# A change to a kernel

A Trainium2 kernel in raw Bass. Each change is traced through the code before it is run; then its result is given, and at the end why.

## The inputs

From the reference program:

~~~python
D_MODEL = 1024
BATCH = 1
SEQ = 512
DEPTH = 2
CHUNK = 64
Q_BLOCK = 128
DIFF_HEADS = 4
DIFF_QK_DIM = 64
DIFF_V_DIM = 2 * DIFF_QK_DIM
DIFF_QK_WIDTH = DIFF_HEADS * 2 * DIFF_QK_DIM
DIFF_WIDTH = DIFF_HEADS * DIFF_V_DIM
SSM_WIDTH = D_MODEL - DIFF_WIDTH
SSM_GROUP = 16
SSM_GROUPS = SSM_WIDTH // SSM_GROUP
SSM_STATE = 64
EVEN_IN = 2 * DIFF_QK_WIDTH + DIFF_WIDTH + SSM_WIDTH
FOX_HEAD_DIM = 64
FOX_HEADS = D_MODEL // FOX_HEAD_DIM
FOX_IN = 3 * D_MODEL + FOX_HEADS
D_FF = 4 * D_MODEL
ROPE_THETA = 10000.0
LN_EPS = 1e-5
RMS_EPS = 1e-6
DEEPNORM_ALPHA = (2 * DEPTH) ** 0.25
DEEPNORM_BETA = (8 * DEPTH) ** -0.25
N_EVEN = (DEPTH + 1) // 2
N_ODD = DEPTH // 2
kernel_name = "hybrid_diffattn_s5_fox_deepnorm"
~~~

The reference program's inputs, by name, type and shape:

~~~text
x: float32 [1, 512, 1024]
ab_w_in: float32 [1, 1024, 2048]
ab_lambda: float32 [1, 4, 64]
ab_subln_g: float32 [1, 4, 128]
ssm_a_re: float32 [1, 32, 64]
ssm_a_im: float32 [1, 32, 64]
ssm_log_dt: float32 [1, 32]
ssm_b_re: float32 [1, 32, 64, 16]
ssm_b_im: float32 [1, 32, 64, 16]
ssm_c_re: float32 [1, 32, 16, 64]
ssm_c_im: float32 [1, 32, 16, 64]
ssm_d: float32 [1, 512]
ssm_glu_w: float32 [1, 512, 512]
ssm_glu_b: float32 [1, 512]
ab_w_out: float32 [1, 1024, 1024]
fox_w_in: float32 [1, 1024, 3088]
fox_b_f: float32 [1, 16]
fox_w_out: float32 [1, 1024, 1024]
ln1_g: float32 [2, 1024]
ln1_b: float32 [2, 1024]
ffn_w1: float32 [2, 1024, 4096]
ffn_w2: float32 [2, 4096, 1024]
ln2_g: float32 [2, 1024]
ln2_b: float32 [2, 1024]
~~~

## The kernel

This version passes the check below. Parts that the changes do not touch are left out, as marked.

~~~python
import math
from contextlib import ExitStack
import numpy as np
import concourse.bass as bass
from concourse import mybir
F32 = mybir.dt.float32
F32R = mybir.dt.float32r
BF16 = mybir.dt.bfloat16
I32 = mybir.dt.int32
ALU = mybir.AluOpType
ACT = mybir.ActivationFunctionType
AX = mybir.AxisListType
P = 128
D = 1024
S = 512
KB = D // P
TT = S // P
D_FF = 4 * D
SLAB_K = 4
COLS = 512
HEADS_STAGE = 8
DH = 64
ALPHA = 4.0 ** 0.25
LN_EPS = 1e-5
RMS_EPS = 1e-6
LAM_INIT = 0.8 - 0.6 * math.exp(-0.3 * 0)
NEG = -1.0e30
GROUPS = 32
GCH = 16
NSTATE = 64
L = 8
NCH = S // L
GB = 8
NB = GROUPS // GB
KD = 2 * L - 1
C_ID, C_SW64, C_SW32, C_TRI, C_MASK0, C_MASK1, C_CC, C_SS, C_SGN = 0, 128, 256, 384, 896, 1024, 1152, 1664, 2176
# ... lines 37 to 72 stand in the diff
    if isinstance(r, int):
        if value + per * r > 0:
            eng.wait_ge(sem, value + per * r)
    else:
        eng.wait_ge(sem, r * per + value)
def trunk(nc, t):
    with ExitStack() as ctx:
        def sb(name, shape, dt=F32):
            return ctx.enter_context(nc.sbuf_tensor(name, shape, dt))
        def sem(name):
            return ctx.enter_context(nc.semaphore(name))
# ... lines 84 to 94 left out
        hid_hi = sb("hid_hi", [P, 4, S], F32R)
        hid_lo = sb("hid_lo", [P, 4, S], F32R)
        resid = sb("resid", [P, TT, D])
        acc = sb("acc", [P, TT, D])
# ... lines 99 to 102 left out
        stats = sb("stats", [P, TT, 12])
        mv = sb("mv", [P, TT, 2])
        lns = sb("lns", [P, 5, TT])
# ... lines 106 to 133 left out
        lam = view(13376, 8)
        rms = view(13384, 5, TT)
# ... lines 136 to 141 left out
        ln_row = view(15232, 2, D)
# ... lines 143 to 152 left out
        def bank_set(g):
            return banks[4 * (g % 2):4 * (g % 2) + 4]
# ... lines 155 to 157 left out
        pe_event = sem("pe_event")
        const_in, x_in = sem("const_in"), sem("x_in")
# ... lines 160 to 163 left out
        evac_dve = sem("evac_dve")
        act_hi_done = sem("act_hi_done")
        act_ready = sem("act_ready")
# ... lines 167 to 170 left out
        dve_step = sem("dve_step")
# ... lines 172 to 178 stand in the diff
        ln_split = sem("ln_split")
# ... lines 180 to 193 stand in the diff
# ... lines 194 to 220 left out
        pow_r = resf[:, 512:800].rearrange("p (g e) -> p g e", g=GROUPS)
        pow_i = resf[:, 800:1088].rearrange("p (g e) -> p g e", g=GROUPS)
# ... lines 223 to 225 left out
        slot = resf[:, 2048:2688].rearrange("p (i g) -> p i g", g=GROUPS)
        slot_i = resf[:, 2048 + 19 * 32:2048 + 20 * 32].bitcast(I32)
        prev_r = resf[:, 2688:2944].rearrange("p (g e) -> p g e", g=GROUPS)
        prev_i = resf[:, 2944:3200].rearrange("p (g e) -> p g e", g=GROUPS)
# ... lines 230 to 233 left out
        ssm_in, bc_in, u_ready, u8_in, ss_sin_in, ss_sin, ss_par = (
            sem("ss_" + n) for n in ("in", "bc", "u", "u8", "sini", "sin", "par"))
        ss_f, ss_tr, ss_bst, ss_ca, ss_ph, ss_k, ss_kc = (sem("ss_" + n) for n in ("f", "tr", "bst", "ca", "ph", "k", "kc"))
        ss_s, ss_sc, ss_sw, ss_scan, ss_yw, ss_x, ss_y, ss_out = (
# ... lines 238 to 240 left out
        glu_in, glu_y, glu_hi, glu_rhs, glu_sig, glu_full, glu_act = (
            sem("glu_" + n) for n in ("in", "y", "hi", "rhs", "sig", "full", "act"))
        stem_hi, u_out, y_out = sem("stem_hi"), sem("u_out"), sem("y_out")
        block = ctx.enter_context(nc.Block())
# ... lines 245 to 258 stand in the diff
                return w_src(t["fox_w_in"], kh, part * D + half * COLS)
            j = n - SL_OUT1
            return w_src(t["fox_w_out"], j % 2, (j // 2) * COLS)
        def ssm_sp(sp):
# ... lines 263 to 270 left out
            for h in range(2):
                gs = slice(HG * h, HG * (h + 1))
                sp.wait_ge(ss_kc, 4 * h + 4)
                sp.dma_start(t["k_scratch"][:, gs, (L - 1) * GCH:], k_sb[0:GCH, gs, :]).then_inc(k_out[h], 16)
                sp.wait_ge(k_out[h], 16)
# ... lines 276 to 283 stand in the diff
                sp.wait_ge(y_out, 16 * (b + 1))
                for g in range(GB):
# ... lines 286 to 291 stand in the diff
                wait(sp, slab_hi_ready, n - 1, r, per)
                wait(sp, slab_lo_ready, n - 1, r, per)
                sp.dma_start(slab_raw[:, n % 2, :, :], src).then_inc(slab_landed[n % 2], 16)
# ... lines 295 to 307 left out
            for kb in range(2):
                sp.dma_start(xt[:, 4 * kb:4 * kb + 4, :], t["xt"][:, 4 * kb:4 * kb + 4, :]).then_inc(xt_in[kb], 16)
# ... lines 310 to 312 left out
            slab(2, slab_source(2))
            slab(3, slab_source(3))
            sp.dma_start(consth_f, t["const"][:, C_MASK0:C_CC]).then_inc(const_in, 16)
# ... lines 316 to 327 stand in the diff
            slab(SL_L1 + 1, slab_source(SL_L1 + 1))
            sp.dma_start(gate_w[:, :, :], t["fox_w_in"].rearrange("(k p) n -> p k n", p=P)[:, :, 3 * D:3 * D + 16]).then_inc(gate_in, 16)
            def decay_rows(half):
                hs = slice(8 * half, 8 * half + 8)
                sp.dma_start(q_all[DH:DH + 1, :, :], fcum[hs, 0, :]).then_inc(decay_in, 16)
                sp.dma_start(k_all[DH + 1:DH + 2, :, :], fcum[hs, 1, :]).then_inc(decay_in, 16)
# ... lines 334 to 340 left out
            for n in range(SL_L1 + 8, SL_MLP1):
                slab(n, slab_source(n))
            with sp.Fori(0, 3) as r:
# ... lines 344 to 350 stand in the diff
        def _(pe):
            mm = nc.tensor.matmul
            def three(out, a_hi, a_lo, b_hi, b_lo, first, last):
# ... lines 354 to 359 left out
            def weights_left(g, n, kh, nk, r=0, a=None, out_set=None):
                slab_wait(n, r)
                a_hi, a_lo = a or (act_hi, act_lo)
                for c in range(4):
                    for k in range(SLAB_K):
                        cs = slice(c * P, (c + 1) * P)
# ... lines 366 to 372 left out
            def weights_right(g, n, kh, nk, a, base, r=0):
                slab_wait(n, r)
                a_hi, a_lo = a
                for tt in range(TT):
                    for k in range(SLAB_K):
                        ts = slice(tt * P, (tt + 1) * P)
                        ins = three(bank_set(g)[tt][:, :], a_hi[:, base + k, ts], a_lo[:, base + k, ts],
                                    slab_hi[:, n % 2, k, :], slab_lo[:, n % 2, k, :],
                                    kh == 0 and k == 0, kh == nk - 1 and k == SLAB_K - 1)
                    if kh == nk - 1:
                        ins.then_inc(pe_event, 1)
                if kh < nk - 1:
                    ins.then_inc(pe_event, 1)
# ... lines 386 to 504 left out
            for b in range(NB):
                if b + 1 < NB:
                    swap_states(b + 1)
                if b % 2 == 0:
                    pe.wait_ge(t_in[b // 2], 16 * L)
                pe.wait_ge(ss_x, b + 1)
                for g in range(b * GB, (b + 1) * GB):
                    col = (g - b * GB) * NCH
                    out = banks[4 + b][:, col:col + NCH]
                    mm(out, t_mat[:, g, :], u8[:, g, :], start=True, stop=False)
# ... lines 515 to 533 stand in the diff
                            ins.then_inc(ln_psum, 1)
            def mlp(g0, n0, r, d0, h0, ready):
                for c in range(2):
                    g, n, rr = g0 + 3 * c, n0 + 4 * c, r
                    dv = d0 + 8 * c
                    wait(pe, evac_dve, dv - 4, rr, 16)
                    for kh in range(2):
                        if isinstance(r, int) and r == 0 and c == 0:
                            pe.wait_ge(act_ready, ready + 4 * kh)
                        weights_left(g, n + kh, kh, 2, rr)
                    wait(pe, evac_dve, dv, rr, 16)
                    slab_wait(n + 2, rr)
                    for half in range(2):
                        if half:
                            wait(pe, relu_done, h0 + 4 * c + 4, rr, 8)
                            slab_wait(n + 3, rr)
                        for k in range(SLAB_K):
                            if half == 0:
                                wait(pe, hid_ready, h0 + 4 * c + k + 1, rr, 8)
                            for tt in range(TT):
                                ts = slice(tt * P, (tt + 1) * P)
                                ins = three(bank_set(g + 1 + half)[tt][:, :], hid_hi[:, k, ts], hid_lo[:, k, ts],
                                            slab_hi[:, (n + 2 + half) % 2, k, :], slab_lo[:, (n + 2 + half) % 2, k, :],
                                            k == 0, k == SLAB_K - 1)
                                if k == SLAB_K - 1:
                                    ins.then_inc(pe_event, 1)
# ... lines 560 to 624 left out
            for half in range(2):
                n0, g0 = SL_L1 + 6 * half, G_L1 + 3 * half
# ... lines 627 to 637 left out
                fox_pair_pe(half, 0, True, False)
# ... lines 639 to 645 stand in the diff
                mlp(G_MLP1, SL_MLP1, r, EVAC_DVE_LN[2], 32, 44)
        class Steps:
            def __init__(self, eng, sem_):
                self.eng, self.sem, self.count, self.r, self.per = eng, sem_, 0, 0, 0
            def step(self, ins):
                self.count += 1
                ins.then_inc(self.sem, 1)
            def settle(self):
                wait(self.eng, self.sem, self.count, self.r, self.per)
            def pipelined(self, n, per_body, body):
                body(0, True, False)
                start = self.count
                with self.eng.Fori(1, n - 1) as r:
                    self.count, self.r, self.per = start - per_body, r, per_body
                    body(r, False, False)
                    assert self.count == start, self.count - start
                self.count, self.r, self.per = start + (n - 2) * per_body, 0, 0
                body(n - 1, False, True)
        @block.vector
        def _(dve):
            st = Steps(dve, dve_step)
            tt_, ts_, stt = nc.vector.tensor_tensor, nc.vector.tensor_scalar, nc.vector.scalar_tensor_tensor
            def split(n, r=0):
                wait(dve, slab_hi_ready, n + 1, r, 8)
                tt_(slab_lo[:, n % 2, :, :], slab_raw[:, n % 2, :, :], slab_hi[:, n % 2, :, :].bitcast(F32),
                    ALU.subtract).then_inc(slab_lo_ready, 1)
# ... lines 672 to 674 left out
            def do(ins):
                st.step(ins)
                st.settle()
# ... lines 678 to 748 left out
            def power_tables():
# ... lines 750 to 753 left out
                for n in (1, 2, 4):
                    t1 = flat1[:, 0:GROUPS * n].rearrange("p (g e) -> p g e", g=GROUPS)
                    t2 = flat2[:, 0:GROUPS * n].rearrange("p (g e) -> p g e", g=GROUPS)
                    br = pow_r[:, :, n:n + 1].broadcast_to([P, GROUPS, n])
                    bi = pow_i[:, :, n:n + 1].broadcast_to([P, GROUPS, n])
                    cmul(pow_r[:, :, n + 1:2 * n + 1], pow_i[:, :, n + 1:2 * n + 1],
# ... lines 760 to 767 stand in the diff
                for n in range(5):
                    cmul(cr[:, n + 1, :], ci[:, n + 1, :], cr[:, n, :], ci[:, n, :], cr[:, n, :], ci[:, n, :], sl[13], sl[14])
                for _ in range(2):
                    do(tt_(mag, mag, mag, ALU.mult))
                tt_(mag8, mag, mag, ALU.mult).then_inc(ss_par, 1)
            discretise_angles()
            for kb in range(2):
                ks = slice(4 * kb, 4 * kb + 4)
                dve.wait_ge(stem_hi, kb + 1)
# ... lines 777 to 784 stand in the diff
                nc.vector.tensor_copy(mask_h[m], consth_f[:, m, :]).then_inc(consth_ready, 1)
# ... lines 786 to 789 left out
            nc.vector.tensor_reduce(lam[:, 0:2], lam_pr[:, :, :], AX.X, ALU.add).then_inc(lam_sum, 1)
            dve.wait_ge(lam_exp, 1)
# ... lines 792 to 796 left out
            def rotary(g, j, dst):
                dve.wait_ge(rope_in, 16)
                for c in range(4):
                    dve.wait_ge(rot_swapped, 4 * j + c + 1)
                    st.step(tt_(rot_t[:, 0, :], rot_x[:, c, :], rot_c[:, 0, :], ALU.mult))
                    st.step(tt_(rot_t[:, 1, :], bank_set(g)[c][:, :], rot_c[:, 1, :], ALU.mult))
                    st.settle()
# ... lines 804 to 810 stand in the diff
            split(6)
# ... lines 812 to 817 stand in the diff
                st.step(stt(tmp, tmp, -0.5, x, ALU.mult, ALU.mult))
                st.settle()
                return stt(out, tmp, 1.5, y, ALU.add, ALU.mult)
            def diff_head(r, first, last):
# ... lines 822 to 842 left out
                def O_(i):
# ... lines 844 to 846 left out
                    st.settle()
# ... lines 848 to 858 stand in the diff
                def L_(k):
                    wait(dve, at_ns, k + 1, r, 1)
                    tt_(act_lo[:, bass.ds(r + k, 1), :], banks[7][:, :].unsqueeze(1),
                        act_hi[:, bass.ds(r + k, 1), :].bitcast(F32), ALU.subtract).then_inc(act_ready, 1)
# ... lines 863 to 878 left out
                if last:
# ... lines 880 to 886 stand in the diff
# ... lines 887 to 895 left out
            def entering_states(b):
                bs, n = slice(b * GB, (b + 1) * GB), NCH - 1
                if b:
                    dve.wait_ge(ss_x, b)
                dve.wait_ge(ss_scan, b + 1)
                dve.wait_ge(ss_yw, b + 1)
                st.step(tt_(work3[:, :, 0:n], y_buf[:, bs, 0:n], e_cos[:, bs, 0:n], ALU.mult))
                st.step(tt_(work4[:, :, 0:n], banks[b][:, :].rearrange("p (g c) -> p g c", g=GB)[:, :, 0:n],
# ... lines 904 to 910 stand in the diff
# ... lines 911 to 924 left out
            for b in range(4):
                dve.wait_ge(glu_hi, b + 1)
                tt_(hid_lo[:, b, :], y_t[:, b, :], hid_hi[:, b, :].bitcast(F32), ALU.subtract).then_inc(glu_rhs, 1)
            for b in range(4):
                dve.wait_ge(glu_sig, b + 1)
                dve.wait_ge(glu_act, max(b - 1, 0)) if b > 1 else None
                yv = y_t[:, b, :].rearrange("p (i c) -> p c i", i=L)
                sv = tmp_a[:, b % 2, :].rearrange("p (i c) -> p c i", i=L)
# ... lines 933 to 976 stand in the diff
                    for k in range(4):
                        wait(dve, relu_done, h0 + 4 * c + k + 1, r, 8)
                        tt_(tmp_b[:, k % 2, :], tmp_a[:, k % 2, :], tmp_a[:, k % 2, :], ALU.mult).then_inc(sq_done, 1)
                        wait(dve, sq_done, h0 + 4 * c + k + 1, r, 8)
                        wait(dve, hid_hi_done, h0 + 4 * c + k + 1, r, 8)
                        tt_(hid_lo[:, k, :], tmp_b[:, k % 2, :], hid_hi[:, k, :].bitcast(F32),
# ... lines 983 to 1002 stand in the diff
# ... lines 1003 to 1005 left out
            stt(logf[:, 1, :, :], logf[:, 0, :, :], -1.0, logf[:, 0, :, :], ALU.mult, ALU.max).then_inc(gate_z, 1)
            dve.wait_ge(gate_z, 3)
            stt(logf[:, 3, :, :], logf[:, 0, :, :], 0.0, logf[:, 2, :, :], ALU.min, ALU.subtract).then_inc(gate_log, 1)
# ... lines 1009 to 1050 left out
            for half in range(2):
                n0, g0 = SL_L1 + 6 * half, G_L1 + 3 * half
# ... lines 1053 to 1055 left out
                for c in range(4):
                    dve.wait_ge(pe_event, BANK_EVENT[g0 + 1, c])
                    st.step(nc.vector.tensor_copy(k_all[0:DH, 2 * c, :], bank_set(g0 + 1)[c][0:DH, :]))
                    nc.vector.tensor_copy(k_all[0:DH, 2 * c + 1, :], bank_set(g0 + 1)[c][DH:P, :]).then_inc(evac_k1, 1)
                split(n0 + 5)
                split(n0 + 6)
                split(n0 + 7)
# ... lines 1063 to 1078 stand in the diff
        @block.scalar
        def _(sc):
            act = nc.scalar.activation
            def split(n, r=0):
                if isinstance(r, int):
                    sc.wait_ge(slab_landed[n % 2], 16 * ((n + 8 * r) // 2 + 1))
                else:
                    wait(sc, slab_landed[n % 2], 16 * (n // 2 + 1), r, 64)
# ... lines 1087 to 1108 stand in the diff
                sc.wait_ge(pe_event, BANK_EVENT[G_Q, c])
                act(rot_x[:, c, :], bank_set(G_Q)[c][:, :], ACT.Copy, scale=DH ** -0.5).then_inc(rot_copied, 1)
            split(5)
            split(6)
            for c in range(4):
                sc.wait_ge(pe_event, BANK_EVENT[G_K, c])
                sc.wait_ge(rot_done, c + 1)
                act(rot_x[:, c, :], bank_set(G_K)[c][:, :], ACT.Copy).then_inc(rot_copied, 1)
# ... lines 1117 to 1125 left out
            def diff_head(r, first, last):
                def E_(i):
                    n = P * (i % TT + 1)
                    for m in range(2):
# ... lines 1130 to 1132 left out
                        act(e_buf[:, 2 * (i % 2) + m, 0:n], banks[2 * (i % 2) + m][:, 0:n], ACT.Exp,
                            bias=neg_max[:, col:col + 1], accum_out=z_sum[:, col:col + 1]).then_inc(at_e, 1)
                def Q_(i):
                    wait(sc, at_o, i + 1, r, 4)
# ... lines 1137 to 1147 stand in the diff
                if first:
                    E_(0)
                    E_(1)
# ... lines 1151 to 1165 stand in the diff
                            ACT.Copy).then_inc(ss_kc, 1)
# ... lines 1167 to 1184 left out
            for b in range(4):
                sc.wait_ge(glu_y, b + 1)
                act(hid_hi[:, b, :], y_t[:, b, :], ACT.Copy).then_inc(glu_hi, 1)
            for b in range(4):
                sc.wait_ge(pe_event, BANK_EVENT[G_GLU, b])
                if b > 1:
                    sc.wait_ge(glu_full, b - 1)
                act(tmp_a[:, b % 2, :], bank_set(G_GLU)[b][:, :], ACT.Sigmoid,
# ... lines 1193 to 1212 stand in the diff
                    for k in range(4):
                        m = h0 + 4 * c + k + 1
                        wait(sc, pe_event, BANK_EVENT[g, k], r, 2 * CHUNK_EVENTS)
                        wait(sc, sq_done, m - 2, r, 8)
                        wait(sc, hid_hi_done, m - 2, r, 8)
                        act(tmp_a[:, k % 2, :], bank_set(g)[k][:, :], ACT.Relu).then_inc(relu_done, 1)
# ... lines 1219 to 1233 stand in the diff
            sc.wait_ge(gate_z, 1)
            act(logf[:, 2, :, :], logf[:, 1, :, :], ACT.Exp, scale=-1.0).then_inc(gate_z, 1)
            sc.wait_ge(gate_z, 2)
            act(logf[:, 2, :, :], logf[:, 2, :, :], ACT.Ln, bias=1.0).then_inc(gate_z, 1)
            def fox_pair(half, r, first, last):
                u0 = 32 * half
                def H_(k):
                    wait(sc, fx_x, 4 * half + k + 1, r, 1)
                    hi, b0 = (hid_hi, 0) if half == 0 else (act_hi, 4)
# ... lines 1243 to 1253 left out
            for half in range(2):
                n0, g0 = SL_L1 + 6 * half, G_L1 + 3 * half
# ... lines 1256 to 1264 left out
                for i in range(TT):
                    sc.wait_ge(pe_event, BANK_EVENT[g0 + 2, i])
                    act(v_nat[:, i, :], bank_set(g0 + 2)[i][:, :], ACT.Copy).then_inc(evac_act, 1)
                split(n0 + 7)
                fox_pair(half, 0, True, False)
# ... lines 1270 to 1284 stand in the diff
            def q_slots(q_sem, used, per_used, rows, used0, r):
# ... lines 1286 to 1319 left out
            for h in range(2):
# ... lines 1321 to 1327 stand in the diff
                power_product(prev_r[:, gs, :], prev_i[:, gs, :], bb1[:, gs, :], bb2[:, gs, :],
                              f_half[h], f_scr).then_inc(ss_f, 1)
                pool.wait_ge(ss_f, h + 1)
# ... lines 1331 to 1340 stand in the diff
            q_slots(at_q, at_s, 4, DH, (0, 0), 3)
# ... lines 1342 to 1369 left out
            nc.gpsimd.memset(q_all[DH:DH + 2, :, :], 1.0).then_inc(ones_set, 1)
            nc.gpsimd.memset(k_all[DH:DH + 2, :, :], 1.0).then_inc(ones_set, 1)
            for half in range(2):
# ... lines 1373 to 1375 left out
                with pool.Fori(1, 4) as r:
                    q_slots(fx_q, fx_s, 8, DH + 2, (32 * half - 4, 32 * half), r)
# ... lines 1378 to 1383 stand in the diff
    i = np.arange(P)
# ... lines 1385 to 1434 left out
~~~

## The check

Each version is built for the chip and then run in the instruction-level simulator with its race detector on. The run must end, and the outputs must be finite and agree with the reference within bounds. A version can fail by a data race, a semaphore race, a deadlock, NaN or inf, wrong values, a read of memory that it has not written, or a refusal by the build. The simulator fills memory that was never written with NaN and refuses most reads of bytes that still belong to an earlier tile.

## Change 1, to the kernel above

~~~diff
--- before.py
+++ after.py
@@ -37,36 +37,30 @@
 C_N = 2177
 S_LNG, S_LNB, S_ARE, S_AIM, S_LDT, S_D, S_GLUB, S_BF = 0, 32, 64, 96, 128, 160, 164, 168
 S_N = 184
-SL_U, SL_Q, SL_K, SL_V, SL_GLU, SL_OUT0, SL_MLP0 = 0, 2, 4, 6, 8, 9, 13
+SL_U, SL_Q, SL_K, SL_V, SL_OUT0, SL_GLU, SL_MLP0 = 0, 2, 4, 6, 8, 9, 13
 SL_L1 = 45
 SL_OUT1, SL_MLP1, SL_END = 57, 61, 93
-def group_table():
-    groups = []
-    for s in (SL_U, SL_Q, SL_K, SL_V):
-        groups.append([s, s + 1])
-    groups.append([SL_GLU])
-    groups += [[SL_OUT0, SL_OUT0 + 1], [SL_OUT0 + 2, SL_OUT0 + 3]]
-    for c in range(8):
-        n = SL_MLP0 + 4 * c
-        groups += [[n, n + 1], [n + 2], [n + 3]]
-    for s in range(SL_L1, SL_OUT1, 2):
-        groups.append([s, s + 1])
-    groups += [[SL_OUT1, SL_OUT1 + 1], [SL_OUT1 + 2, SL_OUT1 + 3]]
-    for c in range(8):
-        n = SL_MLP1 + 4 * c
-        groups += [[n, n + 1], [n + 2], [n + 3]]
+G_U, G_Q, G_K, G_V, G_GLU, G_OUT0, G_MLP0, G_L1, G_OUT1, G_MLP1 = 0, 1, 2, 3, 4, 5, 7, 31, 37, 39
+def event_table():
+    order = [(g, 2 * g + kh, kh) for g in (G_U, G_Q, G_K, G_V) for kh in range(2)]
+    order += [(G_OUT0, SL_OUT0, 0), (G_GLU, SL_GLU, 1), (G_OUT0, SL_OUT0 + 2, 1)]
+    order += [(G_OUT0 + 1, SL_OUT0 + 3, 0), (G_OUT0 + 1, SL_OUT0 + 4, 1)]
+    for sl_mlp, g_mlp in ((SL_MLP0, G_MLP0), (SL_MLP1, G_MLP1)):
+        if sl_mlp == SL_MLP1:
+            order += [(G_L1 + j, SL_L1 + 2 * j + kh, kh) for j in range(8) for kh in range(2)]
+        for c in range(8):
+            n, g = sl_mlp + 4 * c, g_mlp + 3 * c
+            order += [(g, n, 0), (g, n + 1, 1), (g + 1, n + 2, 1), (g + 2, n + 3, 1)]
     slab_event, bank_event, e = {}, {}, 0
-    for g, slabs in enumerate(groups):
-        if len(slabs) == 2:
-            e += 1
-            slab_event[slabs[0]] = e
-        for t in range(4):
-            e += 1
-            bank_event[g, t] = e
-        slab_event[slabs[-1]] = e
-    return groups, slab_event, bank_event
-GROUP_SLABS, SLAB_EVENT, BANK_EVENT = group_table()
-G_U, G_Q, G_K, G_V, G_GLU, G_OUT0, G_MLP0, G_L1, G_OUT1, G_MLP1 = 0, 1, 2, 3, 4, 5, 7, 31, 37, 39
+    for g, n, ends in order:
+        if ends:
+            for t in range(4):
+                bank_event[g, t] = e + t + 1
+        e += 4 if ends else 1
+        slab_event[n] = e
+    assert sorted(slab_event) == list(range(SL_END))
+    return slab_event, bank_event
+SLAB_EVENT, BANK_EVENT = event_table()
 EVAC_DVE_LN = [8, 72, 80, 144]
 CHUNK_EVENTS = 13
 def wait(eng, sem, value, r=0, per=0):
@@ -172,7 +166,7 @@
         act_step = sem("act_step")
         pool_step = sem("pool_step")
         ln_var = sem("ln_var")
-        ln_seed = sem("ln_seed")
+        ln_rstd = sem("ln_rstd")
         xhat_ready = sem("xhat_ready")
         ln_psum = sem("ln_psum")
         ln_full = sem("ln_full")
@@ -180,14 +174,12 @@
         row_in = sem("row_in")
         acc_init = sem("acc_init")
         resid_ready = sem("resid_ready")
-        out_ready = sem("out_ready")
+        out_ready, out_ready_pool = sem("out_ready"), sem("out_ready_pool")
         out_done = sem("out_done")
         rot_copied, rot_swapped, rot_done = sem("rot_copied"), sem("rot_swapped"), sem("rot_done")
         at_q, at_s, at_m, at_e, at_p, at_t, at_c, at_v, at_z, at_o, at_sq, at_n, at_x = (
             sem("at_" + n) for n in ("q", "s", "m", "e", "p", "t", "c", "v", "z", "o", "sq", "n", "x"))
-        at_nv = sem("at_nv")
         at_ns = sem("at_ns")
-        at_w = sem("at_w")
         lam_dma, lam_sum, lam_exp, lam_done, subg_in = (
             sem("lam_dma"), sem("lam_sum"), sem("lam_exp"), sem("lam_done"), sem("subg_in"))
         rope_in = sem("rope_in")
@@ -245,14 +237,14 @@
         def w_src(w, kh, c0):
             return w.rearrange("(k p) n -> p k n", p=P)[:, kh * SLAB_K:(kh + 1) * SLAB_K, c0:c0 + COLS]
         def slab_source(n):
-            if n < SL_GLU:
+            if n < SL_OUT0:
                 col = {SL_U: 3, SL_Q: 0, SL_K: 1, SL_V: 2}[n - n % 2]
                 return w_src(t["ab_w_in"], n % 2, col * COLS)
             if n == SL_GLU:
                 return w_src(t["ssm_glu_w"], 0, 0)
             if n < SL_MLP0:
-                j = n - SL_OUT0
-                return w_src(t["ab_w_out"], j % 2, (j // 2) * COLS)
+                kh, h = ((n - SL_OUT0) // 2, 0) if n < SL_OUT0 + 3 else (n - SL_OUT0 - 3, 1)
+                return w_src(t["ab_w_out"], kh, h * COLS)
             if n < SL_OUT1:
                 j = n - SL_L1
                 half, part, kh = j // 6, (j % 6) // 2, j % 2
@@ -276,8 +268,6 @@
                 for j in range(L):
                     src = t["k_scratch"][:, gs, (L - 1 - j) * GCH:(2 * L - 1 - j) * GCH]
                     sp.dma_start(t_mat[j * GCH:(j + 1) * GCH, gs, :], src).then_inc(t_in[h], 16)
-            sp.wait_ge(ss_x, 1)
-            sp.dma_start(resid[:, :, :], t["x"][0].rearrange("(a p) n -> p a n", p=P)).then_inc(x_in, 16)
             for b in range(NB):
                 sp.wait_ge(ss_out, b + 1)
                 sp.dma_start(t["y_scratch"][b], y8[:, b * GB:(b + 1) * GB, :].rearrange("p g c -> p (g c)")).then_inc(y_out, 16)
@@ -286,6 +276,7 @@
                     src = t["y_scratch"][b].rearrange("(i h) (g c) -> h i g c", h=GCH, g=GB)[:, :, g, :]
                     dst = y_t[g * GCH:(g + 1) * GCH, b, :].rearrange("h (i c) -> h i c", i=L)
                     sp.dma_start(dst, src).then_inc(y_in[b], 16)
+            sp.dma_start(resid[:, :, :], t["x"][0].rearrange("(a p) n -> p a n", p=P)).then_inc(x_in, 16)
         @block.sync
         def _(sp):
             def slab(n, src, r=0, per=0):
@@ -316,12 +307,11 @@
             sp.dma_start(rot_c[:, :, :], t["const"][:, C_CC:C_SGN].rearrange("p (a n) -> p a n", a=2)).then_inc(rope_in, 16)
             sp.dma_start(sub_g[:, :], t["ab_subln_g"].rearrange("a h v -> a (h v)").broadcast_to([P, S])).then_inc(subg_in, 16)
             sp.dma_start(lam_in[:, :, :], t["ab_lambda"].broadcast_to([P, 4, DH])).then_inc(lam_dma, 16)
-            for n in range(4, SL_OUT0 + 1):
+            for n in range(4, SL_GLU + 1):
                 slab(n, slab_source(n))
             ssm_sp(sp)
-            for n in range(SL_OUT0 + 1, SL_OUT0 + 3):
+            for n in range(SL_OUT0 + 2, SL_MLP0):
                 slab(n, slab_source(n))
-            slab(SL_OUT0 + 3, slab_source(SL_OUT0 + 3))
             with sp.Fori(0, 4) as r:
                 mlp_slabs(0, SL_MLP0, r)
             slab(SL_L1, slab_source(SL_L1))
@@ -344,7 +334,7 @@
                 mlp_slabs(1, SL_MLP1, r)
             mlp_slabs(1, SL_MLP1, 3)
             for i in range(TT):
-                sp.wait_ge(out_ready, i + 1)
+                sp.wait_ge(*((out_ready_pool, i + 1) if i < 2 else (out_ready, i - 1)))
                 sp.dma_start(t["out"][i * P:(i + 1) * P, :], acc[:, i, :]).then_inc(out_done, 16)
             sp.wait_ge(out_done, 16 * TT)
         @block.tensor
@@ -515,19 +505,21 @@
                     ins = mm(out, ca_half[g // HG][:, (g % HG) * P:(g % HG + 1) * P], x_buf[:, g, :],
                              start=False, stop=True)
                 ins.then_inc(ss_y, 1)
+            pe.wait_ge(ss_out, NB)
+            weights_right(G_OUT0, SL_OUT0, 0, 2, act, 0)
             pe.wait_ge(glu_rhs, 4)
             weights_left(G_GLU, SL_GLU, 0, 1, a=(hid_hi, hid_lo))
-            def out_projection(g0, n0, lo, hi, ready):
-                pe.wait_ge(act_ready, ready)
-                for h in range(2):
-                    weights_right(g0 + h, n0 + 2 * h, 0, 2, lo, 0)
-                    weights_right(g0 + h, n0 + 2 * h + 1, 1, 2, hi, SLAB_K)
-            out_projection(G_OUT0, SL_OUT0, act, act, 16)
+            pe.wait_ge(act_ready, 16)
+            weights_right(G_OUT0, SL_OUT0 + 2, 1, 2, act, SLAB_K)
+            weights_right(G_OUT0 + 1, SL_OUT0 + 3, 0, 2, act, 0)
+            weights_right(G_OUT0 + 1, SL_OUT0 + 4, 1, 2, act, SLAB_K)
             def norm_transposes(l):
-                pe.wait_ge(evac_dve, EVAC_DVE_LN[l])
+                pe.wait_ge(evac_dve, EVAC_DVE_LN[l] - 4)
                 for i in range(TT):
                     pe.wait_ge(xhat_ready, 4 * l + i + 1)
                     for k in range(KB):
+                        if i == 0 and k >= 4:
+                            pe.wait_ge(evac_dve, EVAC_DVE_LN[l] + k - 7)
                         ins = nc.tensor.transpose(norm_bank(k)[:, i * P:(i + 1) * P],
                                                   resid[:, i, k * P:(k + 1) * P], ident)
                         if i == TT - 1:
@@ -639,7 +631,10 @@
                 with pe.Fori(1, 3) as r:
                     fox_pair_pe(half, r, False, False)
                 fox_pair_pe(half, 3, False, True)
-            out_projection(G_OUT1, SL_OUT1, (hid_hi, hid_lo), act, 40)
+            pe.wait_ge(act_ready, 40)
+            for h in range(2):
+                weights_right(G_OUT1 + h, SL_OUT1 + 2 * h, 0, 2, (hid_hi, hid_lo), 0)
+                weights_right(G_OUT1 + h, SL_OUT1 + 2 * h + 1, 1, 2, act, SLAB_K)
             norm_transposes(2)
             mlp(G_MLP1, SL_MLP1, 0, EVAC_DVE_LN[2], 32, 44)
             with pe.Fori(1, 4) as r:
@@ -760,8 +755,9 @@
                          pow_r[:, :, 1:n + 1], pow_i[:, :, 1:n + 1], br, bi, t1, t2)
                 do(ts_(pow_i, pow_i, sgn[:, 0:1], None, ALU.mult))
                 for e in range(L):
-                    st.step(nc.vector.tensor_copy(prev_r[:, :, e], pow_r[:, :, L - e]))
-                    st.step(nc.vector.tensor_copy(prev_i[:, :, e], pow_i[:, :, L - e]))
+                    nc.vector.tensor_copy(prev_r[:, :, e], pow_r[:, :, L - e]).then_inc(ss_par, 1)
+                    nc.vector.tensor_copy(prev_i[:, :, e], pow_i[:, :, L - e]).then_inc(ss_par, 1)
+            def phase_powers():
                 cmul(sl[11], sl[12], c_, s_, c_, s_, sl[13], sl[14])
                 cmul(sl[15], sl[16], sl[11], sl[12], sl[11], sl[12], sl[13], sl[14])
                 cmul(cr[:, 0, :], ci[:, 0, :], sl[15], sl[16], sl[15], sl[16], sl[13], sl[14])
@@ -777,8 +773,10 @@
                 tt_(act_lo[:, ks, :], xt[:, ks, :], act_hi[:, ks, :].bitcast(F32), ALU.subtract).then_inc(act_ready, 4)
                 split(kb)
             discretise_inputs()
+            split(2)
             power_tables()
-            split(2)
+            split(3)
+            phase_powers()
             dve.wait_ge(const_in, 32)
             nc.vector.tensor_copy(ident_h, ident).then_inc(consth_ready, 1)
             for m in range(2):
@@ -804,7 +802,6 @@
                     st.step(tt_(dst[0:DH, 2 * c, :], rot_t[0:DH, 0, :], rot_t[0:DH, 1, :], ALU.add))
                     tt_(dst[0:DH, 2 * c + 1, :], rot_t[DH:P, 0, :], rot_t[DH:P, 1, :], ALU.add).then_inc(rot_done, 1)
                     dve.wait_ge(rot_done, 4 * j + c + 1)
-            split(3)
             split(4)
             split(5)
             rotary(G_Q, 0, q_all)
@@ -812,6 +809,9 @@
             split(7)
             rotary(G_K, 1, k_all)
             split(8)
+            def rsqrt_seed(y, x):
+                do(ts_(y.bitcast(I32), x.bitcast(I32), 1, None, ALU.logical_shift_right))
+                do(ts_(y.bitcast(I32), y.bitcast(I32), -1.0, float(0x5F3759DF), ALU.mult, ALU.add))
             def rsqrt_newton(y, x, tmp, out):
                 st.step(tt_(tmp, y, y, ALU.mult))
                 st.settle()
@@ -848,11 +848,11 @@
                     ts_(o_stage[:, i % TT, :], banks[6][:, 0:P], z_rec[:, 2 * (i % TT):2 * (i % TT) + 1], None,
                         ALU.mult).then_inc(at_o, 1)
                 def N_(k):
-                    wait(dve, at_nv, k + 1, r, 1)
-                    st.step(ts_(rms[:, 2, :], rms[:, 0, :], 1.0 / (2 * DH), RMS_EPS, ALU.mult, ALU.add))
-                    st.settle()
-                    st.step(rsqrt_newton(rms[:, 1, :], rms[:, 2, :], rms[:, 3, :], rms[:, 4, :]))
-                    st.settle()
+                    wait(dve, at_sq, TT * (k + 1), r, TT)
+                    do(ts_(rms[:, 2, :], rms[:, 0, :], 1.0 / (2 * DH), RMS_EPS, ALU.mult, ALU.add))
+                    rsqrt_seed(rms[:, 4, :], rms[:, 2, :])
+                    for _ in range(3):
+                        do(rsqrt_newton(rms[:, 4, :], rms[:, 2, :], rms[:, 3, :], rms[:, 4, :]))
                     for i in range(TT):
                         stt(o_stage[:, i, :], o_stage[:, i, :], rms[:, 4, i:i + 1], sub_g[:, bass.ds(r * P + k * P, P)],
                             ALU.mult, ALU.mult).then_inc(at_n, 1)
@@ -880,7 +880,7 @@
                     O_(TT - 1)
                     N_(0)
                     L_(0)
-            st.pipelined(4, 4 * 2 + 4, diff_head)
+            st.pipelined(4, 4 * 2 + 12, diff_head)
             def chunk_inputs(b):
                 bs = slice(b * GB, (b + 1) * GB)
                 if b:
@@ -904,7 +904,7 @@
                             e_sin[:, bs, 0:n], ALU.mult))
                 st.settle()
                 tt_(x_buf[:, bs, 1:NCH], work3[:, :, 0:n], work4[:, :, 0:n], ALU.subtract).then_inc(ss_x, 1)
-            dve.wait_ge(ss_par, 1)
+            dve.wait_ge(ss_par, 2 * L + 1)
             do(nc.vector.memset(r_tab[:, :, 0], 0.0))
             do(nc.vector.tensor_copy(r_tab[:, :, 1:NCH], mag8.unsqueeze(2).broadcast_to([P, GROUPS, NCH - 1])))
             for h in range(2):
@@ -933,44 +933,44 @@
                 tt_(tmp_b[:, b % 2, :].rearrange("p (c i) -> p c i", i=L), yv, sv, ALU.mult).then_inc(glu_full, 1)
                 dve.wait_ge(glu_act, b + 1)
                 tt_(act_lo[:, 4 + b, :], tmp_b[:, b % 2, :], act_hi[:, 4 + b, :].bitcast(F32), ALU.subtract).then_inc(act_ready, 1)
-            def evac_out(g):
+            def evac_and_norm(l, evac):
                 for i in range(TT):
-                    h = g - (G_OUT0 if g < G_L1 else G_OUT1)
-                    dve.wait_ge(pe_event, BANK_EVENT[g, i])
-                    cs = slice(h * COLS, (h + 1) * COLS)
-                    stt(acc[:, i, cs], resid[:, i, cs], ALPHA, bank_set(g)[i][:, :], ALU.mult, ALU.add).then_inc(evac_dve, 1)
-            def out_projection(g0, n0):
+                    evac(i)
+                    dve.wait_ge(evac_dve, EVAC_DVE_LN[l] - TT + i + 1)
+                    for h in range(2):
+                        st.step(nc.vector.bn_stats(stats[:, i, 6 * h:6 * h + 6], acc[:, i, h * 512:(h + 1) * 512]))
+                    st.settle()
+                    nc.vector.bn_aggr(mv[:, i, :], stats[:, i, :]).then_inc(ln_var, 1)
+                    if i % 2:
+                        s2 = slice(i - 1, i + 1)
+                        dve.wait_ge(ln_var, 4 * l + i + 1)
+                        do(ts_(lns[:, 2, s2], mv[:, s2, 1], LN_EPS, None, ALU.add))
+                        rsqrt_seed(lns[:, 4, s2], lns[:, 2, s2])
+                        for _ in range(3):
+                            do(rsqrt_newton(lns[:, 4, s2], lns[:, 2, s2], lns[:, 3, s2], lns[:, 4, s2]))
+                        stt(lns[:, 1, s2], mv[:, s2, 0], -1.0, lns[:, 4, s2], ALU.mult, ALU.mult).then_inc(ln_rstd, 1)
+            def evac_out(g, h, i):
+                dve.wait_ge(pe_event, BANK_EVENT[g, i])
+                cs = slice(h * COLS, (h + 1) * COLS)
+                stt(acc[:, i, cs], resid[:, i, cs], ALPHA, bank_set(g)[i][:, :], ALU.mult, ALU.add).then_inc(evac_dve, 1)
+            def out_projection(l, g0, n0):
                 split(n0 + 2)
-                evac_out(g0)
+                for i in range(TT):
+                    evac_out(g0, 0, i)
                 split(n0 + 3)
                 split(n0 + 4)
-                evac_out(g0 + 1)
+                evac_and_norm(l, lambda i: evac_out(g0 + 1, 1, i))
                 split(n0 + 5)
-            split(SL_OUT0 + 1)
+            split(SL_OUT0 + 2)
             dve.wait_ge(x_in, 16)
-            out_projection(G_OUT0, SL_OUT0)
-            def layer_norm(l):
-                dve.wait_ge(evac_dve, EVAC_DVE_LN[l])
-                for i in range(TT):
-                    for h in range(2):
-                        st.step(nc.vector.bn_stats(stats[:, i, 6 * h:6 * h + 6], acc[:, i, h * 512:(h + 1) * 512]))
-                st.settle()
-                for i in range(TT):
-                    nc.vector.bn_aggr(mv[:, i, :], stats[:, i, :]).then_inc(ln_var, 1)
-                dve.wait_ge(ln_var, 4 * l + 4)
-                dve.wait_ge(ln_seed, 2 * l + 2)
-                do(ts_(lns[:, 2, :], mv[:, :, 1], LN_EPS, None, ALU.add))
-                do(rsqrt_newton(lns[:, 1, :], lns[:, 2, :], lns[:, 3, :], lns[:, 4, :]))
-                for i in range(TT):
-                    ts_(resid[:, i, :], acc[:, i, :], mv[:, i, 0:1], lns[:, 4, i:i + 1],
-                        ALU.subtract, ALU.mult).then_inc(xhat_ready, 1)
+            out_projection(0, G_OUT0, SL_OUT0 + 1)
             def norm_split(l):
                 for k in range(KB):
                     dve.wait_ge(act_hi_done, 8 * l + k + 1)
                     do(ts_(tmp_a[:, k % 2, :], norm_bank(k)[:, :], small[:, S_LNG + 8 * l + k:S_LNG + 8 * l + k + 1],
                            small[:, S_LNB + 8 * l + k:S_LNB + 8 * l + k + 1], ALU.mult, ALU.add))
                     tt_(act_lo[:, k, :], tmp_a[:, k % 2, :], act_hi[:, k, :].bitcast(F32), ALU.subtract).then_inc(act_ready, 1)
-            def mlp(g0, n0, h0, a0, r, last=False):
+            def mlp(g0, n0, h0, r, norm=None):
                 for c in range(2):
                     g, n = g0 + 3 * c, n0 + 4 * c
                     split(n + 2, r)
@@ -983,20 +983,27 @@
                             ALU.subtract).then_inc(hid_ready, 1)
                     split(n + 3, r)
                     for half in range(2):
-                        if not (last and c == 1):
+                        ends = norm is not None and c == 1
+                        if not ends or (norm == 1 and half == 0):
                             split(n + 4 + half, r)
                         if isinstance(r, int) and r == 0 and c == 0 and half == 0:
                             dve.wait_ge(acc_init, 4 + h0 // 8)
-                        for i in range(TT):
+                        def evac(i):
                             wait(dve, pe_event, BANK_EVENT[g + 1 + half, i], r, 2 * CHUNK_EVENTS)
                             cs = slice(half * COLS, (half + 1) * COLS)
                             tt_(acc[:, i, cs], acc[:, i, cs], bank_set(g + 1 + half)[i][:, :], ALU.add).then_inc(evac_dve, 1)
-            layer_norm(0)
+                        if ends and half == 1:
+                            evac_and_norm(norm, evac)
+                            if norm == 1:
+                                split(n + 5, r)
+                        else:
+                            for i in range(TT):
+                                evac(i)
             norm_split(0)
-            mlp(G_MLP0, SL_MLP0, 0, 0, 0)
-            with dve.Fori(1, 4) as r:
-                mlp(G_MLP0, SL_MLP0, 0, 0, r)
-            layer_norm(1)
+            mlp(G_MLP0, SL_MLP0, 0, 0)
+            with dve.Fori(1, 3) as r:
+                mlp(G_MLP0, SL_MLP0, 0, r)
+            mlp(G_MLP0, SL_MLP0, 0, 3, norm=1)
             norm_split(1)
             dve.wait_ge(gate_w_hi, 1)
             tt_(gw_lo[:, :, :], gate_w[:, :, :], gw_hi[:, :, :].bitcast(F32), ALU.subtract).then_inc(gate_w_split, 2)
@@ -1063,16 +1070,14 @@
                 st.settle()
                 st.pipelined(4, 8, lambda r, first, last: fox_pair(half, r, first, last))
             dve.wait_ge(resid_ready, 4)
-            out_projection(G_OUT1, SL_OUT1)
-            layer_norm(2)
+            out_projection(2, G_OUT1, SL_OUT1)
             norm_split(2)
-            mlp(G_MLP1, SL_MLP1, 32, 0, 0)
+            mlp(G_MLP1, SL_MLP1, 32, 0)
             with dve.Fori(1, 3) as r:
-                mlp(G_MLP1, SL_MLP1, 32, 0, r)
-            mlp(G_MLP1, SL_MLP1, 32, 0, 3, last=True)
-            layer_norm(3)
+                mlp(G_MLP1, SL_MLP1, 32, r)
+            mlp(G_MLP1, SL_MLP1, 32, 3, norm=3)
             dve.wait_ge(row_in, 32 * 4)
-            for i in range(TT):
+            for i in (2, 3):
                 dve.wait_ge(xhat_ready, 12 + i + 1)
                 do(tt_(acc[:, i, :], resid[:, i, :], ln_row[:, 0, :], ALU.mult))
                 tt_(acc[:, i, :], acc[:, i, :], ln_row[:, 1, :], ALU.add).then_inc(out_ready, 1)
@@ -1087,22 +1092,23 @@
                 if n >= 2:
                     wait(sc, pe_event, SLAB_EVENT[n - 2], r, 2 * CHUNK_EVENTS)
                 act(slab_hi[:, n % 2, :, :], slab_raw[:, n % 2, :, :], ACT.Copy).then_inc(slab_hi_ready, 1)
-            sc.wait_ge(ss_sin_in, 1)
-            act(slot[:, 4, :], slot[:, 1, :], ACT.Sin).then_inc(ss_sin, 1)
-            act(slot[:, 5, :], slot[:, 16, :], ACT.Sin).then_inc(ss_sin, 1)
             for kb in range(2):
                 ks = slice(4 * kb, 4 * kb + 4)
                 sc.wait_ge(xt_in[kb], 16)
                 act(act_hi[:, ks, :], xt[:, ks, :], ACT.Copy).then_inc(stem_hi, 1)
                 split(kb)
+                if kb == 0:
+                    sc.wait_ge(ss_sin_in, 1)
+                    act(slot[:, 4, :], slot[:, 1, :], ACT.Sin).then_inc(ss_sin, 1)
+                    act(slot[:, 5, :], slot[:, 16, :], ACT.Sin).then_inc(ss_sin, 1)
             split(2)
-            sc.wait_ge(lam_sum, 1)
-            act(lam[:, 2:4], lam[:, 0:2], ACT.Exp).then_inc(lam_exp, 1)
             for c in range(4):
                 sc.wait_ge(pe_event, BANK_EVENT[G_U, c])
                 act(u_t[:, c, :].rearrange("p (j n) -> p j n", j=L),
                     bank_set(G_U)[c][:, :].rearrange("p (n j) -> p j n", j=L), ACT.Copy).then_inc(u_ready, 1)
             split(3)
+            sc.wait_ge(lam_sum, 1)
+            act(lam[:, 2:4], lam[:, 0:2], ACT.Exp).then_inc(lam_exp, 1)
             split(4)
             sc.wait_ge(act_ready, 8)
             for c in range(4):
@@ -1137,11 +1143,6 @@
                     wait(sc, at_sq, i, r, 4)
                     act(sq_scr[:, :], o_stage[:, i % TT, :], ACT.Square,
                         accum_out=rms[:, 0, i % TT:i % TT + 1]).then_inc(at_sq, 1)
-                def R_(k):
-                    wait(sc, at_sq, TT * (k + 1), r, TT)
-                    act(rms[:, 1, :], rms[:, 0, :], ACT.Ln, bias=RMS_EPS, scale=1.0 / (2 * DH)).then_inc(at_w, 1)
-                    wait(sc, at_w, k + 1, r, 1)
-                    act(rms[:, 1, :], rms[:, 1, :], ACT.Exp, scale=-0.5).then_inc(at_nv, 1)
                 def H_(k):
                     wait(sc, at_x, k + 1, r, 1)
                     act(act_hi[:, bass.ds(r + k, 1), :], banks[7][:, :].unsqueeze(1), ACT.Copy).then_inc(at_ns, 1)
@@ -1151,15 +1152,12 @@
                 for i in range(TT):
                     if i or not first:
                         Q_(i - 1)
-                    if i == 0 and not first:
-                        R_(-1)
                     if i == 2 and not first:
                         H_(-1)
                     if i + 2 < TT or not last:
                         E_(i + 2)
                 if last:
                     Q_(TT - 1)
-                    R_(0)
                     for q in range(8):
                         sc.wait_ge(ss_k, q + 1)
                         act(k_sb[0:GCH, 4 * q:4 * q + 4, :].rearrange("p g n -> p (g n)"), banks[q % 4][0:GCH, :],
@@ -1193,20 +1191,20 @@
                     bias=small[:, S_GLUB + b:S_GLUB + b + 1]).then_inc(glu_sig, 1)
                 sc.wait_ge(glu_full, b + 1)
                 act(act_hi[:, 4 + b, :], tmp_b[:, b % 2, :], ACT.Copy).then_inc(glu_act, 1)
-            for n in range(SL_OUT0 + 1, SL_MLP0 + 2):
+            for n in range(SL_OUT0 + 2, SL_MLP0 + 1):
                 split(n)
-            def norm_seed(l):
-                sc.wait_ge(ln_var, 4 * l + 4)
-                act(lns[:, 0, :], mv[:, :, 1], ACT.Ln, bias=LN_EPS).then_inc(ln_seed, 1)
-                sc.wait_ge(ln_seed, 2 * l + 1)
-                act(lns[:, 1, :], lns[:, 0, :], ACT.Exp, scale=-0.5).then_inc(ln_seed, 1)
+            def normalise(l, pair):
+                sc.wait_ge(ln_rstd, 2 * l + pair + 1)
+                for i in (2 * pair, 2 * pair + 1):
+                    act(resid[:, i, :], acc[:, i, :], ACT.Identity, scale=lns[:, 4, i:i + 1],
+                        bias=lns[:, 1, i:i + 1]).then_inc(xhat_ready, 1)
             def norm_hi(l):
                 for k in range(KB):
                     sc.wait_ge(ln_psum, 8 * l + k + 1)
                     act(act_hi[:, k, :], norm_bank(k)[:, :], ACT.Identity,
                         scale=small[:, S_LNG + 8 * l + k:S_LNG + 8 * l + k + 1],
                         bias=small[:, S_LNB + 8 * l + k:S_LNB + 8 * l + k + 1]).then_inc(act_hi_done, 1)
-            def mlp(g0, n0, h0, r, last=False):
+            def mlp(g0, n0, h0, r, norm=None):
                 for c in range(2):
                     g, n = g0 + 3 * c, n0 + 4 * c
                     split(n + 2, r)
@@ -1219,15 +1217,23 @@
                         wait(sc, relu_done, m, r, 8)
                         act(hid_hi[:, k, :], tmp_a[:, k % 2, :], ACT.Square).then_inc(hid_hi_done, 1)
                     split(n + 3, r)
-                    if not (last and c == 1):
+                    ends = norm is not None and c == 1
+                    if norm != 3 or not ends:
                         split(n + 4, r)
+                    if ends:
+                        normalise(norm, 0)
+                    if norm != 3 or not ends:
                         split(n + 5, r)
-            norm_seed(0)
+                    if ends:
+                        normalise(norm, 1)
+            normalise(0, 0)
+            split(SL_MLP0 + 1)
+            normalise(0, 1)
             norm_hi(0)
             mlp(G_MLP0, SL_MLP0, 0, 0)
-            with sc.Fori(1, 4) as r:
+            with sc.Fori(1, 3) as r:
                 mlp(G_MLP0, SL_MLP0, 0, r)
-            norm_seed(1)
+            mlp(G_MLP0, SL_MLP0, 0, 3, norm=1)
             norm_hi(1)
             sc.wait_ge(gate_in, 16)
             act(gw_hi[:, :, :], gate_w[:, :, :], ACT.Copy).then_inc(gate_w_hi, 1)
@@ -1270,15 +1276,16 @@
                 with sc.Fori(1, 3) as r:
                     fox_pair(half, r, False, False)
                 fox_pair(half, 3, False, True)
-            for n in range(SL_OUT1 + 2, SL_MLP1 + 2):
+            for n in range(SL_OUT1 + 2, SL_MLP1 + 1):
                 split(n)
-            norm_seed(2)
+            normalise(2, 0)
+            split(SL_MLP1 + 1)
+            normalise(2, 1)
             norm_hi(2)
             mlp(G_MLP1, SL_MLP1, 32, 0)
             with sc.Fori(1, 3) as r:
                 mlp(G_MLP1, SL_MLP1, 32, r)
-            mlp(G_MLP1, SL_MLP1, 32, 3, last=True)
-            norm_seed(3)
+            mlp(G_MLP1, SL_MLP1, 32, 3, norm=3)
         @block.gpsimd
         def _(pool):
             st = Steps(pool, pool_step)
@@ -1321,7 +1328,7 @@
                 pool.dma_start(t["k_scratch"][:, h * HG:(h + 1) * HG, 0:(L - 1) * GCH],
                                zeros.rearrange("p (g n) -> p g n", g=HG)).then_inc(zero_out, 16)
             pool.wait_ge(zero_out, 32)
-            pool.wait_ge(ss_par, 1)
+            pool.wait_ge(ss_par, 2 * L)
             pool.wait_ge(act_ready, 8)
             for h in range(2):
                 gs = slice(h * HG, (h + 1) * HG)
@@ -1331,10 +1338,12 @@
             pool.wait_ge(rot_done, 8)
             q_slots(at_q, at_s, 4, DH, (0, 0), 0)
             pool.wait_ge(pe_event, SLAB_EVENT[SL_V + 1])
+            pool.wait_ge(ss_par, 2 * L + 1)
             output_table(0)
             q_slots(at_q, at_s, 4, DH, (0, 0), 1)
             output_table(1)
             q_slots(at_q, at_s, 4, DH, (0, 0), 2)
+            pool.wait_ge(ss_par, 2 * L + 1)
             st.step(nc.gpsimd.memset(e_cos[:, :, 0:1], 1.0))
             st.step(nc.gpsimd.memset(e_sin[:, :, 0:1], 0.0))
             chunk_phases(range(4))
@@ -1378,6 +1387,11 @@
             scaled_residual(2)
             pool.wait_ge(acc_init, 8)
             rows_in(3)
+            for i in range(2):
+                pool.wait_ge(xhat_ready, 12 + i + 1)
+                st.step(nc.gpsimd.tensor_tensor(acc[:, i, :], resid[:, i, :], ln_row[:, 0, :], ALU.mult))
+                st.settle()
+                nc.gpsimd.tensor_tensor(acc[:, i, :], acc[:, i, :], ln_row[:, 1, :], ALU.add).then_inc(out_ready_pool, 1)
 ROPE_THETA = 10000.0
 def constants():
     c = np.zeros((P, C_N), np.float32)
~~~

### Trace

1. Hunks in order.
- Constants: the slabs become OUT0 = 8, GLU = 9, and `event_table` replaces `group_table`.
- Semaphores: `ln_rstd` and `out_ready_pool` are added; `ln_seed`, `at_nv`, `at_w` are dropped.
- SP: `resid` load moved to the end of `ssm_sp`; slab ranges renamed; output waits split over two semaphores.
- PE: first half of OUT0 moved ahead of GLU; finer `evac_dve` waits in `norm_transposes`.
- DVE: `ss_par` counted per copy; `phase_powers` separated; splits 2 and 3 moved; `rsqrt_seed`; `evac_and_norm` replaces `layer_norm`; MLP0 loop peeled.
- ACT: Sin and Exp moved; `R_` and `norm_seed` removed; `normalise` writes `resid`.
- Pool: new `ss_par` values; final rows 0 and 1 computed on Pool.

2. Event table. U, Q, K, V take slabs 0–7 with 1 + 4 events each, so e = 20. Slab 8 gives 21, GLU slab 9 gives 22–25, slab 10 gives 26–29, slab 11 gives 30, slab 12 gives 31–34. PE issues `weights_right(G_OUT0, SL_OUT0, 0, 2, ...)` (one increment), GLU with nk = 1 (four), slab 10 with kh = 1 (four), slab 11 (one), slab 12 (four). These agree. An MLP chunk is 1+4+4+4 = 13 = `CHUNK_EVENTS`. L1 with j in 0..7 covers slabs 45–60, groups 31–38, which contains OUT1 at 37. The assertion over 93 slabs holds.

3. Slab sources. n = 8: kh 0, h 0. n = 10: (2)//2 = 1, h 0. n = 11: kh 0, h 1. n = 12: kh 1, h 1. Each matches its PE use. SP issues 4..9, then 10..12, then MLP from 13; none is skipped.

4. Does the first OUT0 half read `act[0:4]` too early? The old `act_ready` 16 wait now stands after it. The printed guard is `pe.wait_ge(ss_out, NB)`. DVE issues `L_(0)` for head 3 before the SSM work whose `ss_x` PE has already awaited, and DVE is strict FIFO; `act_hi` precedes `L_` through `at_ns`. Banks 4–7 held the SSM output; `ss_out` at 4 follows that output's evacuation by its name and by SP's use of `y8`, though its increment is unseen. GLU uses banks 0–3, so the open accumulation in 4–7 does not share a bank with it.

5. Slab splits 8 and 9. DVE prints `split(8)` and then `split(SL_OUT0 + 2)` = 10, before `out_projection(0, G_OUT0, 9)` with 11, 12, 13, 14. ACT resumes at 10. The splits of 9 on DVE and of 8 and 9 on ACT lie in omitted lines; whether they use literals or names is not visible.

6. Could the splits and norms around OUT0 deadlock? ACT does 10, 11, 12, 13, normalise pair 0, 14, pair 1. `split(13)` needs slab 11's event, which needs DVE `split(11)`: done. `ln_rstd` 1 needs `BANK_EVENT[6,1]`, which needs slab 12's lo: DVE splits it before `evac_and_norm`. DVE's `split(14)` comes after the norms, so pair 1 waits on nothing circular. OUT1 repeats the pattern with 59–62.

7. `norm_transposes` now waits for 4 of 8 evacuations, then k−7 for k ≥ 4: k = 4 needs 5, k = 7 needs 8. This requires `norm_bank(0..3)` to be the first-evacuated set. Groups 5, 29, 37 are odd, hence banks 4–7. `norm_bank` is omitted, but the MLP after it begins on odd groups 7 and 39 and waits only `ready + 4 * kh`, which for kh = 0 fits only if the first four norm banks are banks 4–7. The new order is consistent with that.

8. Norm arithmetic. `evac_dve` waits are EVAC−4+i+1: 5..8, 69..72, 77..80, 141..144, the right totals. `ln_var` waits 4l+i+1 at odd i, and `ln_rstd` reaches 2l+2. The shift gives i>>1, then −x + 0x5F3759DF passes through fp32, losing at most some low bits; integers in that fp32 step are exact only below 2^24, but this is only a seed, and three Newton steps follow. The ACT form acc·rstd − mean·rstd equals the old one. Are `resid` rows free to overwrite? For norms 0 and 2, each row's evacuation read precedes `ln_rstd`.

9. Step counts in `diff_head`. `D_` gives 2 × 4 = 8. `N_`: 1 + 2 seed + 3 × 3 = 12. The declared `4 * 2 + 12` is 20. The removed `R_` carried the wait on `at_sq`; `N_` now holds `wait(dve, at_sq, TT * (k + 1), r, TT)`, at the tail 4 + 12 = 16. ACT's next write of `rms[:, 0, 0]` waits `at_o` of the next head's `O_(0)`. `O_(0)` overwrites `o_stage[0]`, so it must follow `N_(-1)`, which settles its read. The loop lines fixing that place are omitted.

10. `ss_par`: 16 copies, then mag8 makes 17. Pool's 16 guards `prev_r`/`prev_i`, and FIFO DVE keeps the seventeenth last. `output_table` and `chunk_phases` wait 17, and DVE's `r_tab` waits 2L+1. `power_product` now overlaps `phase_powers`; `prev` occupies 2688–3200 and slots 2048–2688, disjoint. `f_half`'s address is omitted.

11. Startup. ACT `split(0)` needs only its landing, so Sin follows without a cycle. Exp after `split(3)`: DVE does `split(3)` before `lam_sum`, and ACT's `split(3)` needs slab 1's event, which DVE's `split(1)` served. No cycle is seen. The later `resid` load still precedes `dve.wait_ge(x_in, 16)`, before the first evacuation.

12. Peeled MLP. With r = 3 the ACT split of n+4 = 21 stands for 45 and waits `SLAB_EVENT[19]` + 78, slab 43. DVE splits 45 before half 0's evacuation and 46 after the norm; ACT splits 46 between pairs. `norm=3` skips both on both engines.

13. Final rows. Pool issues `rows_in(3)` and then reads `ln_row` after only `xhat_ready`. DVE has `dve.wait_ge(row_in, 32 * 4)`; Pool prints none. The Trainium skill's DMA page says that only the full completion count shows the data has landed. Whether the helper `rows_in` ends in its own wait is in omitted lines, so this remains open. In time, the load starts after `acc_init` 8, long before layer 3's norm, so stale values are unlikely, but a race detector would object if no wait exists. Pool's acc writes follow ACT's read by `xhat_ready` 13 and 14. SP waits `out_ready_pool` 1, 2 and `out_ready` 1, 2: counts agree.

14. Weighing. The printed counts, waits and event order close. The riskiest new access is Pool's read of `ln_row`, with `row_in` unprinted on Pool; next are the hidden splits of slabs 8 and 9. No printed line proves a fault. The forecast is a pass, with a data race on `ln_row` as the main alternative.

Verdict before the run: it passes the check (chance of passing: 60 in 100).

### Result

The version passed the check.

## Why change 1 passed

A near version deadlocked:

~~~text
DeadlockException: Deadlock detected!
simulate(): machine quiescent with 24 timeline(s) still parked — deadlock:
  core 0 I-5559: parked on SemWait { wait: SyncWait { sync_type: semaphore, id: 102, ant_name: Some("slab_hi_ready"), wait_mode: sem_ge_imm, wait_value: Some(4), wait_reg: None }, receive_overhead_ns: 7 }
  core 0 I-593: parked on SemWait { wait: SyncWait { sync_type: semaphore, id: 102, ant_name: Some("slab_hi_ready"), wait_mode: sem_ge_imm, wait_value: Some(4), wait_reg: None }, receive_overhead_ns: 12 }
[cut]
~~~

From that version to this one:

~~~diff
--- before.py
+++ after.py
@@ -180,7 +180,5 @@
         at_q, at_s, at_m, at_e, at_p, at_t, at_c, at_v, at_z, at_o, at_sq, at_n, at_x = (
             sem("at_" + n) for n in ("q", "s", "m", "e", "p", "t", "c", "v", "z", "o", "sq", "n", "x"))
-        at_nv = sem("at_nv")
         at_ns = sem("at_ns")
-        at_w = sem("at_w")
         lam_dma, lam_sum, lam_exp, lam_done, subg_in = (
             sem("lam_dma"), sem("lam_sum"), sem("lam_exp"), sem("lam_done"), sem("subg_in"))
@@ -1105,6 +1103,4 @@
                     act(slot[:, 5, :], slot[:, 16, :], ACT.Sin).then_inc(ss_sin, 1)
             split(2)
-            sc.wait_ge(lam_sum, 1)
-            act(lam[:, 2:4], lam[:, 0:2], ACT.Exp).then_inc(lam_exp, 1)
             for c in range(4):
                 sc.wait_ge(pe_event, BANK_EVENT[G_U, c])
@@ -1112,4 +1108,6 @@
                     bank_set(G_U)[c][:, :].rearrange("p (n j) -> p j n", j=L), ACT.Copy).then_inc(u_ready, 1)
             split(3)
+            sc.wait_ge(lam_sum, 1)
+            act(lam[:, 2:4], lam[:, 0:2], ACT.Exp).then_inc(lam_exp, 1)
             split(4)
             sc.wait_ge(act_ready, 8)
~~~

The tight place is DVE's `split(3)`. The change moves it from after the `rotary` definition to before `phase_powers()`, ahead of the reduction that does `.then_inc(lam_sum, 1)`. DVE's `split(3)` waits `slab_hi_ready` >= n + 1 = 4, which only ACT's fourth split, `split(3)`, supplies. ACT's `sc.wait_ge(lam_sum, 1)` must therefore come after its own `split(3)`, where this version puts it. ACT's `split(3)` needs only its landing and slab 1's PE event, and the U evacuation before it needs slabs 0 and 1, so the chain starts.

The near version kept the `lam_sum` wait after `split(2)`. ACT waited for `lam_sum`, while DVE stood at `slab_hi_ready` >= 4 before producing it. The message shows two waits on `slab_hi_ready` with value 4. It names no engines, and the rest is cut. Likely they are two of these three: DVE's `split(3)`, SP's `slab(5)`, whose wait is n - 1 = 4, and PE's `slab_wait(3)`, whose wait is n + 1 = 4. ACT's wait on `lam_sum` is not among the printed lines.

In the earlier kernel the same ACT order was safe, because DVE's `split(3)` came after the `lam_sum` reduction.

The rule comes from the code: each engine passes its waits in program order, and these two formed a cycle. Neither version was run on a chip.

The trace in hindsight. Step 11 decided it: "DVE does `split(3)` before `lam_sum`", and ACT's `split(3)` needs only slab 1's event. With that DVE order, ACT's `lam_sum` wait ahead of its own `split(3)` deadlocked the near version, though step 14 ranked the `ln_row` read and the hidden splits as riskier.

Steps 5, 7, 9, 10 and 13 rested partly on left-out lines: the splits of slabs 8 and 9, `norm_bank`, the place of `N_(-1)`, the address of `f_half`, and `rows_in`. The pass settles these for the checker only. The possible `ln_row` race in step 13 was not reported in this version. Whether `rows_in` itself waits stays unprinted.

To carry over. When one engine's wait for a semaphore is moved past, or left before, work that another engine needs to reach that semaphore's increment, write both instruction orders side by side: here ACT's `split(3)` had to precede its `lam_sum` wait once DVE's `split(3)` preceded the `lam_sum` increment.
